# A change to a kernel

A Trainium2 kernel in Tile for eight cores. Each change is traced through the code before it is run; then its result is given, and at the end why.

## The inputs

From the reference program:

~~~python
D_MODEL = 1024
BATCH = 1
SEQ = 256
DEPTH = 1
DEC_BATCH = 1
DEC_SEQ = 1024
PAST_LEN = 128
N_ATTN_HEADS = 8
N_KV_HEADS = 2
ATTN_HEAD_DIM = 64
WINDOW = 128
ATTN_BLOCK = 128
ROPE_THETA = 10000.0
N_GLA_HEADS = 4
GLA_KEY_DIM = 64
GLA_VALUE_DIM = 128
GLA_GATE_RANK = 16
GLA_GATE_NORMALIZER = 16.0
GLA_CHUNK = 64
D_FF = 2816
EPS = 1e-6
ATTN_Q = N_ATTN_HEADS * ATTN_HEAD_DIM
ATTN_KV = N_KV_HEADS * ATTN_HEAD_DIM
GLA_QK = N_GLA_HEADS * GLA_KEY_DIM
GLA_V = N_GLA_HEADS * GLA_VALUE_DIM
MIX_WIDTH = ATTN_Q + GLA_V
IN_SPLIT_OFFSETS = [ATTN_Q, ATTN_Q + ATTN_KV, ATTN_Q + 2 * ATTN_KV, ATTN_Q + 2 * ATTN_KV + GLA_QK, ATTN_Q + 2 * ATTN_KV + 2 * GLA_QK, ATTN_Q + 2 * ATTN_KV + 2 * GLA_QK + GLA_V, ATTN_Q + 2 * ATTN_KV + 2 * GLA_QK + 2 * GLA_V, ATTN_Q + 2 * ATTN_KV + 2 * GLA_QK + 2 * GLA_V + GLA_GATE_RANK]
IN_PROJ_WIDTH = ATTN_Q + 2 * ATTN_KV + 2 * GLA_QK + 2 * GLA_V + 2 * GLA_GATE_RANK
kernel_name = 'hymba_swa_gla_macaron_encoder'
def setup_float32(seed: int = 0) -> dict:
    key = jax.random.key(0)
    ks = jax.random.split(key, 24)
    f32 = jnp.float32
    def w(k, shape, fan_in):
        return jax.random.normal(k, shape, f32) * (fan_in ** -0.5)
    def gain(k, shape):
        return 1.0 + 0.01 * jax.random.normal(k, shape, f32)
    return {
        'x_prompt': jax.random.normal(ks[0], (BATCH, SEQ, D_MODEL), f32),
        'x_sample': jax.random.normal(ks[1], (DEC_BATCH, DEC_SEQ, D_MODEL), f32),
        'norm_ffn1': gain(ks[2], (DEPTH, D_MODEL)),
        'w_ffn1_gate': w(ks[3], (DEPTH, D_MODEL, D_FF), D_MODEL),
        'w_ffn1_up': w(ks[4], (DEPTH, D_MODEL, D_FF), D_MODEL),
        'w_ffn1_down': w(ks[5], (DEPTH, D_FF, D_MODEL), D_FF),
        'norm_mix': gain(ks[6], (DEPTH, D_MODEL)),
        'w_in': w(ks[7], (DEPTH, D_MODEL, IN_PROJ_WIDTH), D_MODEL),
        'attn_sink': 0.5 * jax.random.normal(ks[8], (DEPTH, N_ATTN_HEADS), f32),
        'w_gla_decay_fwd': w(ks[9], (DEPTH, GLA_GATE_RANK, GLA_QK), GLA_GATE_RANK),
        'b_gla_decay_fwd': 0.1 * jax.random.normal(ks[10], (DEPTH, GLA_QK), f32),
        'w_gla_decay_bwd': w(ks[11], (DEPTH, GLA_GATE_RANK, GLA_QK), GLA_GATE_RANK),
        'b_gla_decay_bwd': 0.1 * jax.random.normal(ks[12], (DEPTH, GLA_QK), f32),
        'gla_out_norm': gain(ks[13], (DEPTH, GLA_VALUE_DIM)),
        'w_out': w(ks[14], (DEPTH, MIX_WIDTH, D_MODEL), MIX_WIDTH),
        'norm_ffn2': gain(ks[15], (DEPTH, D_MODEL)),
        'w_ffn2_gate': w(ks[16], (DEPTH, D_MODEL, D_FF), D_MODEL),
        'w_ffn2_up': w(ks[17], (DEPTH, D_MODEL, D_FF), D_MODEL),
        'w_ffn2_down': w(ks[18], (DEPTH, D_FF, D_MODEL), D_FF),
        'norm_final': gain(ks[19], (D_MODEL,)),
    }
def setup_float32(seed=0):
    import zlib
    import numpy as np
    out = dict(_drawn_inputs(seed))
    spreads = {}
    factors = {'norm_ffn1': 8.0,
     'norm_mix': 6.739,
     'attn_sink': 8.0,
     'b_gla_decay_fwd': 4.622,
     'b_gla_decay_bwd': 4.784,
     'gla_out_norm': 8.0,
     'norm_ffn2': 8.0,
     'norm_final': 5.676}
    for name, (base, spread) in spreads.items():
        noise = np.random.default_rng([zlib.crc32(name.encode()), seed]).standard_normal(out[name].shape)
        drawn = base * np.exp(spread * noise) if base else spread * noise
        out[name] = __import__('jax').numpy.asarray(drawn.astype(out[name].dtype))
    for name, factor in factors.items():
        out[name] = (out[name] * factor).astype(out[name].dtype)
    return out
def setup_inputs():
    return {k: jnp.asarray(v).astype(jnp.bfloat16) for k, v in setup_float32(0).items()}
~~~

## The kernel

This version passes the check below. Parts that the changes do not touch are left out, as marked.

~~~python
from contextlib import ExitStack
import numpy as np
import ml_dtypes
from concourse import bass, mybir
from concourse.libnrt import (
    PhysicalAddress,
    get_dma_mask_from_physical,
    logical_to_physical_core_id,
)
BF = mybir.dt.bfloat16
F32 = mybir.dt.float32
AF = mybir.ActivationFunctionType
OP = mybir.AluOpType
PE = mybir.EngineType.PE
# ... lines 15 to 17 left out
NT = 320
# ... lines 19 to 21 left out
BLK = ((0, 128), (128, 128), (256, 64))
# ... lines 23 to 39 left out
def _tables():
# ... lines 41 to 44 left out
    rope = np.zeros((8, 128, 2, NT), np.float32)
    amask = np.zeros((8, 128, 1024), np.float32)
    gm = np.zeros((8, 128, 6), np.float32)
    for c in range(8):
        g = c // 2
        pos = np.concatenate([256 * g + np.arange(256), 64 * g + np.arange(64)]).astype(np.float32)
# ... lines 51 to 79 left out
    up, vp = np.arange(64)[:, None], np.arange(64)[None, :]
    cst[0:64, 768:832] = ((up <= vp) * 1.0 - (up < 32)) / 16.0
    cst[0:64, 832:896] = ((up >= vp) * 1.0 - (up >= 32)) / 16.0
    cst[:, 896:897] = (u < 64) / 16.0
    cst[:, 897:898] = (u >= 64) / 16.0
    cst[0:64, 898:899] = (up < 32) / 16.0
    cst[0:64, 899:900] = (up >= 32) / 16.0
# ... lines 87 to 91 left out
def kernel(tc, ins, outs):
    nc = tc.nc
    V, S, G, T, D = nc.vector, nc.scalar, nc.gpsimd, nc.tensor, nc.sync
# ... lines 95 to 101 stand in the diff
        mask = get_dma_mask_from_physical(arm.pa.phys, pp)
        return dict(pid=pa.pnc, routing_id=pa.rid, dma_engine_mask=mask)
    def incs(arm, src, dst):
        a = logical_to_physical_core_id(src, arm.node_id_4, trn_type="TRN2")
        b = logical_to_physical_core_id(dst, arm.node_id_4, trn_type="TRN2")
        return bin(get_dma_mask_from_physical(a, b)).count("1")
    with ExitStack() as es:
# ... lines 109 to 112 left out
        def bank(name, dt=F32):
            return pb.tile([128, 512 if dt == F32 else 1024], dt, name=name, tag="b")
        def dbank(name):
            return pg.tile([128, 2, 512], F32, name=name, tag="gu")
# ... lines 117 to 119 left out
        def st(shape, dt, name, tag=None, til=None):
            a, b = ph[0], ph[0] if til is None else til
            size = int(np.prod(shape[1:])) * (4 if dt == F32 else 2)
            size = -(-size // 32) * 32
            if tag in tags:
                off = tags[tag]
            else:
                off = 0
                for o, e in sorted((o, e) for o, e, x, y in placed if x <= b and a <= y):
                    if off + size <= o:
                        break
                    off = max(off, e)
                if tag:
                    tags[tag] = off
            placed.append((off, off + size, a, b))
            return sb.tile(shape, dt, name=name, tag=name, offset=off)
        def wt(shape, dt, name, tag):
            return wk.tile(shape, dt, name=name, tag=tag)
        last_mm = [None]
        def mm(out, lhsT, rhs, start, stop):
            last_mm[0] = T.matmul(out, lhsT=lhsT, rhs=rhs, start=start, stop=stop)
        def bc(ap, n):
            return ap.unsqueeze(1).to_broadcast([ap.shape[0], n, ap.shape[1]])
        r1 = st([128, 8, NT], BF, "r1", til=9)
# ... lines 144 to 157 stand in the diff
        )
        sems = list(cc.sems)
        def pair_send(dst, src):
            sem = sems.pop()
            for arm in tc.SwitchCoreId([POOL], n=128):
                peer = dict(
                    pid=arm.pa.pnc ^ 1,
# ... lines 165 to 167 left out
                cc.remote_dma(dst, src, remote_sem=sem, **peer)
            return lambda: cc.wait_inc(sem, 16, acquire=[dst])
# ... lines 170 to 177 left out
        D.dma_start(out=cst[:, 0:128], in_=tabs["cst"][:, 0:128])
        D.dma_start(out=xp[:], in_=ins["x_prompt"][0, :, :])
        for i, nm in enumerate(("norm_ffn1", "norm_mix", "norm_ffn2", "norm_final")):
            S.dma_start(out=grow[8 * i : 8 * i + 8, :], in_=ins[nm][:].flatten().rearrange("(a b) -> a b", b=128))
        S.dma_start(out=grow[32:33, :], in_=ins["gla_out_norm"][:, :])
        FC = ((0, 2), (2, 4), (4, 6), (6, 8), (8, 10), (10, 11))
        def make_gu(i, til):
# ... lines 185 to 188 left out
            for c, (a, b) in enumerate(FC):
                for lst, nm in ((wg, "gate"), (wu, "up")):
                    src = ins[f"w_ffn{i}_{nm}"][0].rearrange("(k p) f -> p k f", p=128)
                    for kh in range(2 if i == 2 and b - a == 2 else 1):
                        ks = slice(4 * kh, 4 * kh + 4) if i == 2 and b - a == 2 else slice(0, 8)
                        loads.append((lst[c][:, ks, :], src[:, ks, a * 128 : b * 128]))
            def gate(k, f):
                c = [j for j, (a, b) in enumerate(FC) if a <= f < b][0]
# ... lines 197 to 199 left out
        def make_d(i, til):
            wd = [st([128, 1024], BF, f"w{i}d{k}", til=til) for k in range(11)]
            loads = [(wd[k][:], ins[f"w_ffn{i}_down"][0, k * 128 : k * 128 + 128, :]) for k in range(11)]
            return wd, loads
        gate1, lg1 = make_gu(1, 9)
        wd1, ld1 = make_d(1, 2)
# ... lines 206 to 213 stand in the diff
        eps = st([128, 1], F32, "eps", til=9)
# ... lines 215 to 220 stand in the diff
        D.dma_start(out=win[:, :, 0:32], in_=w_in[:, :, 2304:2336])
        D.dma_start(out=win[:, :, 32:96], in_=w_in[:, :, bass.ds(par * 64 + 512, 64)])
        D.dma_start(out=win[:, :, WGQ : WGQ + 128], in_=w_in[:, :, bass.ds(par * 128 + 768, 128)])
        D.dma_start(out=win[:, :, WGK : WGK + 128], in_=w_in[:, :, bass.ds(par * 128 + 1024, 128)])
        D.dma_start(out=win[:, :, WV : WV + 64], in_=w_in[:, :, bass.ds(par * 64 + 640, 64)])
        D.dma_start(out=win[:, :, WV + 64 : WV + 320], in_=w_in[:, :, bass.ds(par * 256 + 1280, 256)])
        D.dma_start(out=win[:, :, WQ : WQ + 256], in_=w_in[:, :, bass.ds(par * 256, 256)])
        D.dma_start(out=win[:, :, WGG : WGG + 256], in_=w_in[:, :, bass.ds(par * 256 + 1792, 256)])
        G.tensor_copy(out=win[:, :, 96:160], in_=win[:, :, 32:96])
# ... lines 230 to 259 stand in the diff
            off = (i // 2) * 512 + (i % 2) * 128
            D.dma_start(out=wout[:, i, :], in_=w_out[bass.ds(par * 256 + off, 128), :])
        late = []
        def pump(n):
            for o, i in late[:n]:
                d = D.dma_start(out=o, in_=i)
                tc.add_manual_dep(
                    d.ins,
                    last_mm[0].ins.name,
                    mybir.DependencyInfo(mybir.DependencyClass.Sync, mybir.DependencyReason.DATA),
                    reason="paced weight load",
                )
            del late[:n]
        gains = st([128, 33], F32, "gains", til=9)
        gffn1, gmix, gffn2, ggla = gains[:, 0:8], gains[:, 8:16], gains[:, 16:24], gains[:, 32:33]
# ... lines 275 to 277 left out
        for mi in range(4):
            tp = bank("tp", BF)
# ... lines 280 to 308 left out
        for f in range(11):
            gu = dbank("gu")
            for w in range(2):
                for k in range(8):
                    mm(gu[:, w, 0:NT], gate1(k, f)[w], xg[:, k, :], k == 0, k == 7)
            if f == 0:
                ss = bank("ss")
                for k in range(8):
                    mm(ss[:, 0:NT], ones[:], xq[:, k, :], k == 0, k == 7)
                R1 = rstat(ss[:, 0:NT], NT, "R1", 1.0 / 1024)
                S.preload_act_table_set("silu_and_others")
            tmp = wt([128, 2, NT], BF, "gutmp", "t1")
            V.tensor_tensor(out=tmp[:], in0=gu[:, :, 0:NT], in1=bc(R1[:], 2), op=OP.mult)
# ... lines 322 to 329 stand in the diff
        s1 = st([128, 8, NT], BF, "s1")
        xm = st([128, 8, NT], BF, "xm", til=3)
        xmq = st([128, 8, NT], BF, "xmq", til=3)
        gate2, late[:] = make_gu(2, 9)
        def down1(dn, m, ks):
            for k in ks:
                mm(dn[:, 0:NT], wd1[k][:, 128 * m : 128 * m + 128], h1[:, k, :], k == 0, k == 10)
        def down1_out(dn, m):
            S.activation(s1[:, m, :], dn[:, 0:NT], AF.Copy, scale=0.5)
            V.scalar_tensor_tensor(
                out=x1[:, m, :], in0=dn[:, 0:NT], scalar=0.5, in1=xT[:, m, :], op0=OP.mult, op1=OP.add
            )
        def recv1(a, b):
# ... lines 343 to 348 stand in the diff
        for m in range(2):
            down1(dns[m], m, range(10))
        for m in range(2):
# ... lines 352 to 354 left out
        for pi, (a, b) in enumerate(PIECES[1:], 1):
            for m in range(a, b):
                dn = bank("dn")
                down1(dn, m, range(11))
                down1_out(dn, m)
                if m in (3, 5):
                    pump(1)
            waits.append(pair_send(r1[:, a:b, :], s1[:, a:b, :]))
# ... lines 363 to 383 stand in the diff
            mm(ss[:, 0:NT], ones[:], xmq[:, k, :], k == 0, k == 7)
        R = rstat(ss[:, 0:NT], NT, "Rm", 1.0 / 1024)
        V.tensor_tensor(out=rT[0:32, :], in0=pr[0:32, 0:NT], in1=R[0:32, :], op=OP.mult)
        dq = dbank("dq")
        for j in range(2):
            for k in range(8):
                mm(dq[:, j, 0:NT], win[:, k, WQ + 128 * j : WQ + 128 * j + 128], xm[:, k, :], k == 0, k == 7)
        z01, z2 = bank("z01"), bank("z2")
        for i, (o, n) in enumerate(BLK):
            dst = z01[:, 256 * i : 256 * i + 256] if i < 2 else z2[0:64, 0:256]
            mm(dst, rT[:, o : o + n], wdec[:], True, True)
        sn = bank("sn")
        for i, (o, n) in enumerate(BLK):
# ... lines 397 to 414 left out
        S.copy(out=qraw[:], in_=dq[:, :, 0:NT])
        rn = st([128, 3], F32, "rn")
# ... lines 417 to 423 left out
        gqk = st([128, 2, NT], BF, "gqk")
        V.tensor_tensor(out=gqk[:], in0=dg[:, :, 0:NT], in1=bc(R[:], 2), op=OP.mult)
        V.tensor_tensor(out=csR[:], in0=rope[:], in1=bc(R[:], 2), op=OP.mult)
        cb = dbank("cb")
        for i, (o, n) in enumerate(BLK):
            for d in range(2):
                tri = cst[:, 512 + 128 * d : 640 + 128 * d] if i < 2 else cst[0:64, 768 + 64 * d : 832 + 64 * d]
                ext = cst[:, 896:898] if i < 2 else cst[0:64, 898:900]
                lh = la[0:n, i, 128 * d : 128 * d + 128]
                mm(cb[:, d, o : o + n], lh, tri, True, True)
                mm(cb[:, d, 320 + 2 * i : 322 + 2 * i], lh, ext, True, True)
        sc = st([128, 2, 6], F32, "sc")
        S.activation(sc[:], cb[:, :, 320:326], AF.Exp)
        e2 = wt([128, 2, NT], BF, "e2", "t1")
# ... lines 438 to 456 stand in the diff
            base, r = lg - lg % 8, lg % 8
            g, p = r // 2, r % 2
            for j in range(3):
                to = arm_peer(arm, base + 2 * ((g + 3 - j) % 4) + p)
# ... lines 461 to 471 stand in the diff
                mm(dk[:, j, 0:NT], win[:, k, w : w + 128], xm[:, k, :], k == 0, k == 7)
        pump(2)
        kt = wt([128, 2, NT], BF, "kt", "t1")
        V.tensor_tensor(out=kt[:], in0=dk[:, :, 0:NT], in1=csR[:], op=OP.mult)
# ... lines 476 to 496 stand in the diff
            lg = arm.logical
            base, r = lg - lg % 8, lg % 8
            g, p = r // 2, r % 2
            nx = arm_peer(arm, base + 2 * ((g + 1) % 4) + p)
            pvv = arm_peer(arm, base + 2 * ((g + 3) % 4) + p)
            cc.remote_dma(nk[:, 0, :], kr[:, 128:256], remote_sem=semk, **nx)
            cc.remote_dma(nk[:, 1, :], kr[:, 0:128], remote_sem=semk, **pvv)
# ... lines 504 to 542 stand in the diff
            base, r = lg - lg % 8, lg % 8
            g, p = r // 2, r % 2
            for j in range(3):
                to = arm_peer(arm, base + 2 * ((g + 3 - j) % 4) + p)
                cc.remote_dma(gr[:, j, :], gs[:], remote_sem=semg, **to)
            tot = sum(incs(arm, base + 2 * ((g + j) % 4) + p, lg) for j in (1, 2, 3))
            cc.wait_inc(semg, tot, acquire=[gr[:]])
        qp = dbank("qp")
        for j in range(2):
            mm(qp[:, j, 0:NT], cst[:, 128:256], qraw[:, j, :], True, True)
        qc = wt([128, 2, NT], BF, "qc", "t1")
# ... lines 554 to 565 stand in the diff
            ap_ = bank("ap")
            for i in range(2):
# ... lines 568 to 574 stand in the diff
                in0=ap_[:].rearrange("p (a c) -> p a c", a=2), in1=gmask, op=OP.mult,
            )
            am.append(a)
        app = bank("app")
# ... lines 579 to 585 stand in the diff
                out=amp[:].rearrange("p (h d) c -> p h d c", d=2)[:, :, d, :],
                in0=app[0:64, 0:256].rearrange("p (h d c) -> p h d c", h=2, d=2)[:, :, d, :],
                in1=bc(cst[0:64, 1024 + 128 * d : 1088 + 128 * d], 2),
                op=OP.mult,
            )
        nsink = st([128, 10], F32, "nsink")
        sinkf = st([128, 10], F32, "sinkf")
        for c in range(2):
            V.tensor_copy(out=sinkf[:, 4 * c : 4 * c + 4], in_=sinkb[:, 0:4])
        V.tensor_copy(out=sinkf[:, 8:10], in_=sinkb[:, 8:10])
        V.tensor_scalar(out=nsink[:], in0=sinkf[:], scalar1=-1.0, scalar2=None, op0=OP.mult)
        mx = st([128, 10], F32, "mx")
        nm = st([128, 10], F32, "nm")
# ... lines 599 to 612 stand in the diff
            us_ = []
# ... lines 614 to 622 stand in the diff
            ps = []
            for u, sp in units:
                V.tensor_reduce(out=mx[:, u : u + 1], in_=sp[:, 0:w], axis=mybir.AxisListType.X, op=OP.max)
                V.scalar_tensor_tensor(
                    out=nm[:, u : u + 1], in0=mx[:, u : u + 1], scalar=-0.125, in1=nsink[:, u : u + 1], op0=OP.mult, op1=OP.min
                )
                p_ = st([128, 384], BF, f"p_{u}", tag=f"p_{u % 4}")
                S.activation(p_[:, 0:w], sp[:, 0:w], AF.Exp, bias=nm[:, u : u + 1], scale=0.125, accum_out=den[:, u : u + 1])
                ps.append(p_)
            u0, u1 = units[0][0], units[-1][0] + 1
            V.tensor_tensor(out=es_[:, u0:u1], in0=nm[:, u0:u1], in1=sinkf[:, u0:u1], op=OP.add)
# ... lines 634 to 642 stand in the diff
            if i < 0:
                return nk[:, 0, :], nv[:, 0, :]
# ... lines 645 to 719 stand in the diff
                mm(sin[:, 128 * c : 128 * c + 128], diag[:, c, j, :], gr[:, j, 128 * c : 128 * c + 128], j == 0, j == 2)
        SS = {}
        for d in range(2):
            for i in range(3):
                SS[d, i] = st([128, 128], BF, f"SS{d}{i}")
                c = 2 * d + (i == 2)
                src = sin[:, 128 * c : 128 * c + 128]
                if i == 1 - d:
# ... lines 728 to 742 stand in the diff
                    rhs = am[h][:, 2 * i + d, :] if i < 2 else amp[:, 2 * h + d, :]
                    mm(og[:, h, o : o + n], gv[0:n, i, 128 * h : 128 * h + 128], rhs, first, False)
# ... lines 745 to 771 stand in the diff
        x2, xf, xfq = [], [], []
        for si, (o, n) in enumerate(SUBS):
            x2.append(x1[:, :, o : o + n])
            xf.append(st([128, 8, n], BF, f"xf_{si}", til=9))
            xfq.append(st([128, 8, n], BF, f"xfq_{si}", til=9))
        s2 = [st([128, 8, n], BF, f"s2_{i}") for i, (_, n) in enumerate(SUBS)]
        waits2 = []
        xb2 = st([128, 8, 128], BF, "xb2", til=9)
        for si, (o, n) in enumerate(SUBS):
            per = 512 // n
            for m0 in range(0, 8, per):
                op_ = bank("op_")
# ... lines 784 to 789 left out
                if m0 + per in (4, 8):
                    ms = slice(m0 + per - 4, m0 + per)
                    waits2.append(pair_send(r2[si][:, ms, :], s2[si][:, ms, :]))
# ... lines 793 to 801 left out
        V.tensor_copy(out=xb2[:], in_=x2[1])
# ... lines 803 to 852 left out
        for m0 in range(0, 8, 4):
# ... lines 854 to 863 left out
            waits.append(pair_send(r3[0][:, m0 : m0 + 4, :], s3[0][:, m0 : m0 + 4, :]))
# ... lines 865 to 870 left out
        def gather(i, n, yo):
            sem = sems.pop()
            hn = n // 2
            if i < 2:
                dst = outs[1][0].rearrange("(g t) d -> t g d", g=4)[128 * i : 128 * i + 128, :, :]
            else:
                dst = outs[0][0].rearrange("(g t) d -> t g d", g=4)
            for arm in tc.SwitchCoreId([POOL, SP], n=ARMS):
# ... lines 879 to 882 left out
                cc.remote_dma(fb[i][rows, g, :], yo[rows, :], remote_sem=sem, **arm_peer(arm, base))
                if r == 0:
                    cc.wait_inc(sem, sum(incs(arm, base + c, base) for c in range(8)), acquire=[fb[i][:]])
# ... lines 886 to 907 left out
        for h in range(2):
            hs = slice(512 * h, 512 * h + 512)
# ... lines 910 to 915 left out
            waits.append(pair_send(r3[1][:, hs], s3[1][:, hs]))
        for h in range(2):
            waits[7 + h]()
            hs = slice(512 * h, 512 * h + 512)
# ... lines 920 to 922 left out
        V.tensor_tensor(out=ssn[:, 0:1], in0=ssn[:, 0:1], in1=ssn[:, 3:4], op=OP.add)
        S.activation(rr[:, 0:1], ssn[:, 0:1], AF.Ln, bias=eps[:], scale=1.0 / 1024)
        S.activation(rr[:, 0:1], rr[:, 0:1], AF.Exp, scale=-0.5)
        V.tensor_scalar(out=yo0[:, 0:640], in0=yg[:, 0:640], scalar1=rr[:, 0:1], scalar2=None, op0=OP.mult)
        S.activation(yo0[:, 640:1024], yg[:, 640:1024], AF.Copy, scale=rr[:, 0:1])
        gather(0, 128, yo0)
~~~

## The check

Each version is built for the chip and then run in the instruction-level simulator with its race detector on. The run must end, and the outputs must be finite and agree with the reference within bounds. A version can fail by a data race, a semaphore race, a deadlock, NaN or inf, wrong values, a read of memory that it has not written, or a refusal by the build. The simulator fills memory that was never written with NaN and refuses most reads of bytes that still belong to an earlier tile. Tile gives a tile its slot at its first write; tiles of one tag take their slots in the order in which the code first writes them, while other ready work may be reordered; a deadlock over slots is found when the kernel is built. The race detector takes semaphore waits and drains, with what follows from them, as order. Queue order serves between TensorE's matmuls and transposes, except in the row-tile case below; on another engine it does not order a compute instruction's write after an earlier compute instruction's read, whatever the distance. It also counts as data races, when nothing orders them, two engines on one PSUM bank and 32-partition quadrant, reads included; two matmuls from different row tiles of one tiling mode into one bank and quadrant; and two Pool instructions in which different Q7 cores both read or both write the same 16 partitions, the cores being counted from each operand's start partition. A wait on an engine's compute instruction covers its earlier compute instructions. Most reads of SBUF or PSUM bytes last written under another tensor's name are refused, padding included.

## Change 1, to the kernel above

~~~diff
--- before.py
+++ after.py
@@ -95,7 +95,6 @@
     tabs = {k: nc.inline_tensor(a, name="tab_" + k) for k, a in _tables().items()}
     pid = D.partition_id()
     par = pid % 2
-    pid_a = S.partition_id()
     def arm_peer(arm, lg):
         pp = logical_to_physical_core_id(lg, arm.node_id_4, trn_type="TRN2")
         pa = PhysicalAddress.from_phys(pp)
@@ -144,14 +143,13 @@
         r2 = [st([128, 8, n], BF, f"r2_{i}", til=9) for i, (_, n) in enumerate(SUBS)]
         r3 = [st([128, 8, 192], BF, "r3_0", til=9), st([128, 1024], BF, "r3_1", til=9)]
         nk = st([128, 2, 128], BF, "nk", til=9)
-        nv = st([128, 2, 192], BF, "nv", til=9)
+        nv = st([128, 2, 64], BF, "nv", til=9)
         pk = st([128, 3, 64], BF, "pk", til=9)
-        pv = st([128, 3, 192], BF, "pv", til=9)
+        pv = st([128, 3, 64], BF, "pv", til=9)
         gr = st([128, 3, 512], BF, "gr", til=9)
         grd = st([128, 3, 4], F32, "grd", til=9)
         fb = [st([n, 4, 1024], BF, f"fb{i}", til=9) for i, n in enumerate((128, 128, 64))]
-        for t in (nv, pv):
-            G.memset(t[:], 0.0)
+        G.memset(pv[:], 0.0)
         shared = [r1, nk, nv, pk, pv, gr, grd, *r2, *r3, *fb]
         cc = es.enter_context(
             tc.collective(replica_groups=[list(range(8))], shared_outs=[t[:] for t in shared], sems=20)
@@ -206,8 +204,6 @@
         for o, i in lg1[:2]:
             D.dma_start(out=o, in_=i)
         D.dma_start(out=cst[:, 128:1280], in_=tabs["cst"][:, 128:1280])
-        for o, i in lg1[2:] + ld1:
-            D.dma_start(out=o, in_=i)
         ident = cst[:, 0:128]
         ones = st([128, 128], BF, "ones", til=9)
         V.memset(ones[:], 1.0)
@@ -215,6 +211,35 @@
         V.memset(eps[:], EPS)
         ln8 = st([128, 1], F32, "ln8", til=9)
         V.memset(ln8[:], float(np.log(0.125)))
+        rope = st([128, 2, NT], BF, "rope", til=9)
+        amask = st([128, 1024], BF, "amask", til=9)
+        gm = st([128, 6], F32, "gm", til=9)
+        wdec = st([128, 256], BF, "wdec", til=9)
+        sinkb = st([128, 10], BF, "sinkb", til=9)
+        gfin = st([128, 1024], BF, "gfin", til=9)
+        G.memset(wdec[:], 0.0)
+        def load_tables():
+            small, big = [], []
+            small.append((gm[:], tabs["gm"][bass.ds(pid, 1)].rearrange("a p n -> (a p) n")))
+            small.append((wdec[0:16, 0:128], ins["w_gla_decay_fwd"][0]))
+            small.append((wdec[16:32, 128:256], ins["w_gla_decay_bwd"][0]))
+            small.append((wdec[32:33, 0:128], ins["b_gla_decay_fwd"][:, :]))
+            small.append((wdec[32:33, 128:256], ins["b_gla_decay_bwd"][:, :]))
+            small.append((sinkb[:, 0:4], ins["attn_sink"][0, :].partition_broadcast(128)))
+            for u in range(2):
+                for e in range(2):
+                    h = 2 * u + e
+                    small.append((sinkb[64 * e : 64 * e + 64, 8 + u : 9 + u], ins["attn_sink"][0, h : h + 1].partition_broadcast(64)))
+            big.append((rope[:], tabs["rope"][bass.ds(pid, 1)].rearrange("a p t n -> (a p) t n")))
+            big.append((amask[:], tabs["amask"][bass.ds(pid, 1)].rearrange("a p n -> (a p) n")))
+            big.append((gfin[:], ins["norm_final"][:].partition_broadcast(128)))
+            for o, i in small + big:
+                D.dma_start(out=o, in_=i)
+        for o, i in lg1[2:]:
+            D.dma_start(out=o, in_=i)
+        load_tables()
+        for o, i in ld1:
+            D.dma_start(out=o, in_=i)
         win = st([128, 8, 1376], BF, "win", til=3)
         w_in = ins["w_in"][0].rearrange("(k p) f -> p k f", p=128)
         WK, WKS, WV, WGQ, WGK, WQ, WGG = 32, 160, 288, 608, 736, 864, 1120
@@ -230,30 +255,6 @@
         for c in range(4):
             o = 32 + 32 * ((c % 2) ^ 1)
             G.tensor_copy(out=win[:, :, WKS + 32 * c : WKS + 32 * c + 32], in_=win[:, :, o : o + 32])
-        rope = st([128, 2, NT], BF, "rope", til=9)
-        amask = st([128, 1024], BF, "amask", til=9)
-        gm = st([128, 6], F32, "gm", til=9)
-        wdec = st([128, 256], BF, "wdec", til=9)
-        sinkb = st([128, 10], BF, "sinkb", til=9)
-        gfin = st([128, 1024], BF, "gfin", til=9)
-        G.memset(wdec[:], 0.0)
-        def load_tables():
-            small, big = [], []
-            small.append((gm[:], tabs["gm"][bass.ds(pid_a, 1)].rearrange("a p n -> (a p) n")))
-            small.append((wdec[0:16, 0:128], ins["w_gla_decay_fwd"][0]))
-            small.append((wdec[16:32, 128:256], ins["w_gla_decay_bwd"][0]))
-            small.append((wdec[32:33, 0:128], ins["b_gla_decay_fwd"][:, :]))
-            small.append((wdec[32:33, 128:256], ins["b_gla_decay_bwd"][:, :]))
-            small.append((sinkb[:, 0:4], ins["attn_sink"][0, :].partition_broadcast(128)))
-            for u in range(2):
-                for e in range(2):
-                    h = 2 * u + e
-                    small.append((sinkb[64 * e : 64 * e + 64, 8 + u : 9 + u], ins["attn_sink"][0, h : h + 1].partition_broadcast(64)))
-            big.append((rope[:], tabs["rope"][bass.ds(pid_a, 1)].rearrange("a p t n -> (a p) t n")))
-            big.append((amask[:], tabs["amask"][bass.ds(pid_a, 1)].rearrange("a p n -> (a p) n")))
-            big.append((gfin[:], ins["norm_final"][:].partition_broadcast(128)))
-            for o, i in small + big:
-                S.dma_start(out=o, in_=i)
         wout = st([128, 4, 1024], BF, "wout", til=4)
         w_out = ins["w_out"][0]
         for i in range(4):
@@ -322,8 +323,6 @@
             sl = wt([128, NT], BF, "slt", "t2")
             S.activation(sl[:], tmp[:, 0, :], AF.Silu)
             V.tensor_tensor(out=h1[:, f, :], in0=tmp[:, 1, :], in1=sl[:], op=OP.mult)
-            if f == 1:
-                load_tables()
         S.preload_act_table_set("natural_log_exp_and_others")
         ph[0] = 2
         x1 = st([128, 8, NT], F32, "x1", til=9)
@@ -343,6 +342,8 @@
             for m in range(a, b):
                 V.tensor_tensor(out=x1[:, m, :], in0=x1[:, m, :], in1=r1[:, m, :], op=OP.add)
                 V.tensor_scalar(out=xm[:, m, :], in0=x1[:, m, :], scalar1=gmix[:, m : m + 1], scalar2=None, op0=OP.mult)
+        def sq1(a, b):
+            for m in range(a, b):
                 S.activation(xmq[:, m, :], x1[:, m, :], AF.Square)
         PIECES = ((0, 2), (2, 4), (4, 6), (6, 7), (7, 8))
         dns = [bank("dn"), bank("dn")]
@@ -363,21 +364,18 @@
             if pi >= 2:
                 waits[pi - 2]()
                 recv1(*PIECES[pi - 2])
+            if pi == 3:
+                sq1(0, 2)
+        sq1(2, 6)
         for pi in (3, 4):
             waits[pi]()
             recv1(*PIECES[pi])
+            sq1(*PIECES[pi])
         ph[0] = 3
         rT = st([128, NT], BF, "rT")
         G.memset(rT[:], 0.0)
         G.memset(rT[32:33, :], 1.0)
-        va = st([128, 3, 192], BF, "va")
-        G.memset(va[:], 0.0)
-        qez = st([128, 2, 2, NT], BF, "qez")
-        G.memset(qez[:], 0.0)
-        qz = st([128, 2, 2, 256], BF, "qz")
-        G.memset(qz[:], 0.0)
-        qzp = st([128, 2, 2, 64], BF, "qzp")
-        G.memset(qzp[:], 0.0)
+        va = st([128, 3, 64], BF, "va")
         pr, ss = bank("pr"), bank("ss2")
         for k in range(8):
             mm(pr[:, 0:NT], win[:, k, 0:128], xm[:, k, :], k == 0, k == 7)
@@ -438,19 +436,23 @@
         S.activation(e2[:], cb[:, :, 0:NT], AF.Exp, scale=-1.0)
         ke = st([128, 2, NT], BF, "ke")
         V.tensor_tensor(out=ke[:], in0=bc(gqk[:, 1, :], 2), in1=e2[:], op=OP.mult)
-        ks = st([128, 2, NT], BF, "ks")
-        for d in range(2):
-            for i, (o, n) in enumerate(BLK):
-                V.tensor_scalar(
-                    out=ks[:, d, o : o + n], in0=ke[:, d, o : o + n],
-                    scalar1=sc[:, d, 2 * i + 1 - d : 2 * i + 2 - d], scalar2=None, op0=OP.mult,
-                )
         dt_ = st([128, 2, 3], F32, "dt")
         scv = sc[:].rearrange("p d (a b) -> p d a b", b=2)
         V.tensor_tensor(out=dt_[:], in0=scv[:, :, :, 0], in1=scv[:, :, :, 1], op=OP.mult)
         gsd = st([128, 2, 2], F32, "gsd")
         V.tensor_tensor(out=gsd[:, :, 0:1], in0=dt_[:, :, 0:1], in1=dt_[:, :, 1:2], op=OP.mult)
         V.tensor_copy(out=gsd[:, :, 1:2], in_=dt_[:, :, 2:3])
+        dsc = st([128, 8, 128], BF, "dsc")
+        scf = st([128, 2], F32, "scf")
+        for d in range(2):
+            V.tensor_tensor(out=scf[:, d : d + 1], in0=sc[:, d, 2 * d + 1 - d : 2 * d + 2 - d], in1=dt_[:, d, 1 - d : 2 - d], op=OP.mult)
+        for i in range(3):
+            for d in range(2):
+                V.tensor_scalar(
+                    out=dsc[:, 2 * i + d, :], in0=ident, scalar1=sc[:, d, 2 * i + 1 - d : 2 * i + 2 - d], scalar2=None, op0=OP.mult
+                )
+        for d in range(2):
+            V.tensor_scalar(out=dsc[:, 6 + d, :], in0=ident, scalar1=scf[:, d : d + 1], scalar2=None, op0=OP.mult)
         semd = sems.pop()
         for arm in tc.SwitchCoreId([POOL], n=ARMS):
             lg = arm.logical
@@ -461,11 +463,31 @@
                 cc.remote_dma(grd[:, j, :], gsd[:].rearrange("p a b -> p (a b)"), remote_sem=semd, **to)
             tot = sum(incs(arm, base + 2 * ((g + j) % 4) + p, lg) for j in (1, 2, 3))
             cc.wait_inc(semd, tot, acquire=[grd[:]])
+        C = st([128, 4, 3], F32, "C")
+        grv = grd[:].rearrange("p j c -> p c j")
+        for d in range(2):
+            order = (2, 1, 0) if d == 0 else (0, 1, 2)
+            q2 = slice(2 * d, 2 * d + 2)
+            V.tensor_copy(out=C[:, q2, order[0]], in_=gm[:, 3 * d + order[0] : 3 * d + order[0] + 1].to_broadcast([128, 2]))
+            V.tensor_scalar(
+                out=C[:, q2, order[1]], in0=grv[:, q2, order[0]],
+                scalar1=gm[:, 3 * d + order[1] : 3 * d + order[1] + 1], scalar2=None, op0=OP.mult,
+            )
+            V.scalar_tensor_tensor(
+                out=C[:, q2, order[2]], in0=grv[:, q2, order[0]], scalar=gm[:, 3 * d + order[2] : 3 * d + order[2] + 1],
+                in1=grv[:, q2, order[1]], op0=OP.mult, op1=OP.mult,
+            )
+        diag = st([128, 4, 3, 128], BF, "diag")
+        for c in range(4):
+            for j in range(3):
+                G.tensor_scalar(out=diag[:, c, j, :], in0=ident, scalar1=C[:, c, j : j + 1], scalar2=None, op0=OP.mult)
+        kd = st([128, 2], F32, "kd")
+        V.tensor_tensor(out=kd[:, 0:1], in0=sc[:, 0, 2:3], in1=dt_[:, 0, 0:1], op=OP.mult)
+        V.tensor_tensor(out=kd[:, 1:2], in0=sc[:, 1, 1:2], in1=dt_[:, 1, 1:2], op=OP.mult)
         e1 = wt([128, 2, NT], BF, "e1", "t1")
         S.activation(e1[:], cb[:, :, 0:NT], AF.Exp, bias=ln8[:])
-        for e in range(2):
-            sl_ = slice(64 * e, 64 * e + 64)
-            V.tensor_tensor(out=qez[sl_, :, e, :], in0=bc(gqk[sl_, 0, :], 2), in1=e1[sl_, :, :], op=OP.mult)
+        qe = st([128, 2, NT], BF, "qe")
+        V.tensor_tensor(out=qe[:], in0=bc(gqk[:, 0, :], 2), in1=e1[:], op=OP.mult)
         dk = dbank("dk")
         for j, w in ((0, WK), (1, WKS)):
             for k in range(8):
@@ -476,21 +498,23 @@
         kr = st([128, NT], BF, "kr")
         V.tensor_tensor(out=kr[:], in0=kt[:, 0, :], in1=kt[:, 1, :], op=OP.add)
         gv = st([128, 3, 256], BF, "gv")
-        ktp = bank("ktp", BF)
-        kn = st([128, 6, 128], BF, "kn")
+        kn = st([128, 8, 128], BF, "kn")
         for i, (o, n) in enumerate(BLK):
             dvi = bank("dvi")
             for k in range(8):
                 mm(dvi[0:n, 0:320], xm[:, k, o : o + n], win[:, k, WV : WV + 320], k == 0, k == 7)
-            V.tensor_scalar(out=va[0:n, i, 64:128], in0=dvi[0:n, 0:64], scalar1=rn[0:n, i : i + 1], scalar2=None, op0=OP.mult)
+            V.tensor_scalar(out=va[0:n, i, :], in0=dvi[0:n, 0:64], scalar1=rn[0:n, i : i + 1], scalar2=None, op0=OP.mult)
             S.activation(gv[0:n, i, :], dvi[0:n, 64:320], AF.Copy, scale=rn[0:n, i : i + 1])
             if i == 0:
-                for i2, (o2, n2) in enumerate(BLK):
-                    for d in range(2):
-                        c = (2 * i2 + d) * 128
-                        T.transpose(ktp[0:n2, c : c + 128], ks[:, d, o2 : o2 + n2], ident)
-                S.copy(out=kn[:, 0:4, :].rearrange("p a b -> p (a b)"), in_=ktp[:, 0:512])
-                V.tensor_copy(out=kn[0:64, 4:6, :].rearrange("p a b -> p (a b)"), in_=ktp[0:64, 512:768])
+                ktp = dbank("ktp")
+                for c in range(8):
+                    i2, d = (c // 2, c % 2) if c < 6 else (c - 6, c - 6)
+                    pos = (0, 1, 2, 3, 6, 7, 4, 5)[c]
+                    o2, n2 = BLK[i2]
+                    mm(ktp[0:n2, pos // 4, 128 * (pos % 4) : 128 * (pos % 4) + 128], ke[:, d, o2 : o2 + n2], dsc[:, c, :], True, True)
+                S.copy(out=kn[:, 0:4, :].rearrange("p a b -> p (a b)"), in_=ktp[:, 0, :])
+                V.tensor_copy(out=kn[:, 4:6, :].rearrange("p a b -> p (a b)"), in_=ktp[:, 1, 0:256])
+                S.copy(out=kn[0:64, 6:8, :].rearrange("p a b -> p (a b)"), in_=ktp[0:64, 1, 256:512])
         pump(2)
         semk = sems.pop()
         for arm in tc.SwitchCoreId([POOL], n=ARMS):
@@ -504,39 +528,36 @@
             for j in range(3):
                 to = arm_peer(arm, base + 2 * ((g + 3 - j) % 4) + p)
                 cc.remote_dma(pk[:, j, :], kr[:, 256:320], remote_sem=semk, **to)
-            cc.remote_dma(nv[:, 0, 64:128], va[:, 1, 64:128], remote_sem=semk, **nx)
-            cc.remote_dma(nv[:, 1, 64:128], va[:, 0, 64:128], remote_sem=semk, **pvv)
+            cc.remote_dma(nv[:, 0, :], va[:, 1, :], remote_sem=semk, **nx)
+            cc.remote_dma(nv[:, 1, :], va[:, 0, :], remote_sem=semk, **pvv)
             for j in range(3):
                 to = arm_peer(arm, base + 2 * ((g + 3 - j) % 4) + p)
-                cc.remote_dma(pv[0:64, j, 64:128], va[0:64, 2, 64:128], remote_sem=semk, **to)
+                cc.remote_dma(pv[0:64, j, :], va[0:64, 2, :], remote_sem=semk, **to)
             tot = 0
             for j in (1, 2, 3):
                 src = base + 2 * ((g + j) % 4) + p
                 tot += (2 if j == 2 else 4) * incs(arm, src, lg)
             cc.wait_inc(semk, tot, acquire=[nk[:], nv[:], pk[:], pv[:]])
         us, up = bank("us"), bank("up")
-        for i, (o, n) in enumerate(BLK):
-            for d in range(2):
-                dst = us[:, (2 * i + d) * 128 : (2 * i + d) * 128 + 128] if i < 2 else up[:, d * 128 : d * 128 + 128]
-                for h in range(2):
+        def ustate(dst, parts):
+            for h in range(2):
+                for x, (c, i) in enumerate(parts):
+                    n = BLK[i][1]
                     mm(
-                        dst[64 * h : 64 * h + 64, :], kn[0:n, 2 * i + d, 64 * h : 64 * h + 64],
-                        gv[0:n, i, 128 * h : 128 * h + 128], True, True,
+                        dst[64 * h : 64 * h + 64, :], kn[0:n, c, 64 * h : 64 * h + 64],
+                        gv[0:n, i, 128 * h : 128 * h + 128], x == 0, x == len(parts) - 1,
                     )
+        ustate(us[:, 0:128], ((4, 0), (2, 1)))
+        ustate(us[:, 256:384], ((5, 1), (1, 0)))
+        ustate(us[:, 128:256], ((6, 2),))
+        ustate(us[:, 384:512], ((7, 2),))
+        ustate(up[:, 0:128], ((0, 0),))
+        ustate(up[:, 128:256], ((3, 1),))
         gs = st([128, 512], BF, "gs")
+        S.copy(out=gs[:], in_=us[:])
         Us = st([128, 2, 128], F32, "Us")
-        gsv = gs[:].rearrange("p (d q c) -> p d q c", d=2, q=2)
-        S.copy(out=gsv[:, :, 1, :], in_=up[:, 0:256].rearrange("p (d c) -> p d c", d=2))
-        S.activation(Us[:, 0, :], us[:, 0:128], AF.Copy, scale=sc[:, 0, 2:3])
-        S.activation(Us[:, 1, :], us[:, 384:512], AF.Copy, scale=sc[:, 1, 1:2])
-        for d in range(2):
-            f = 0 if d == 0 else 3
-            l = 2 if d == 0 else 1
-            t = wt([128, 128], F32, "ulast", "t3")
-            V.tensor_copy(out=t[:], in_=us[:, 128 * l : 128 * l + 128])
-            V.scalar_tensor_tensor(
-                out=gsv[:, d, 0, :], in0=us[:, 128 * f : 128 * f + 128], scalar=dt_[:, d, 1 - d : 2 - d], in1=t[:], op0=OP.mult, op1=OP.add
-            )
+        S.activation(Us[:, 0, :], up[:, 0:128], AF.Copy, scale=sc[:, 0, 2:3])
+        S.activation(Us[:, 1, :], up[:, 128:256], AF.Copy, scale=sc[:, 1, 1:2])
         semg = sems.pop()
         for arm in tc.SwitchCoreId([POOL], n=ARMS):
             lg = arm.logical
@@ -554,12 +575,8 @@
         V.tensor_tensor(out=qc[:], in0=qraw[:], in1=bc(csR[:, 0, :], 2), op=OP.mult)
         qs = wt([128, 2, NT], BF, "qs", "t1")
         V.tensor_tensor(out=qs[:], in0=qp[:, :, 0:NT], in1=bc(csR[:, 1, :], 2), op=OP.mult)
-        for e in range(2):
-            sl_ = slice(64 * e, 64 * e + 64)
-            V.tensor_tensor(out=qz[sl_, :, e, :], in0=qc[sl_, :, 0:256], in1=qs[sl_, :, 0:256], op=OP.add)
-        for e in range(2):
-            sl_ = slice(64 * e, 64 * e + 64)
-            V.tensor_tensor(out=qzp[sl_, :, e, :], in0=qc[sl_, :, 256:320], in1=qs[sl_, :, 256:320], op=OP.add)
+        qr = st([128, 2, NT], BF, "qr")
+        V.tensor_tensor(out=qr[:], in0=qc[:], in1=qs[:], op=OP.add)
         am = []
         gmask = bc(cst[:, 1024:1280], 2)
         for h in range(2):
@@ -568,7 +585,9 @@
                 for d in range(2):
                     c = (2 * i + d) * 128
                     o = 128 * i
-                    mm(ap_[:, c : c + 128], ke[:, d, o : o + 128], qez[:, d, h, o : o + 128], True, True)
+                    mm(
+                        ap_[:, c : c + 128], ke[64 * h : 64 * h + 64, d, o : o + 128], qe[64 * h : 64 * h + 64, d, o : o + 128], True, True
+                    )
             a = st([128, 4, 128], BF, f"am{h}")
             V.tensor_tensor(
                 out=a[:].rearrange("p (a b) c -> p a (b c)", a=2),
@@ -579,7 +598,9 @@
         for h in range(2):
             for d in range(2):
                 c = (2 * h + d) * 64
-                mm(app[0:64, c : c + 64], ke[:, d, 256:320], qez[:, d, h, 256:320], True, True)
+                mm(
+                    app[0:64, c : c + 64], ke[64 * h : 64 * h + 64, d, 256:320], qe[64 * h : 64 * h + 64, d, 256:320], True, True
+                )
         amp = st([64, 4, 64], BF, "amp")
         for d in range(2):
             V.tensor_tensor(
@@ -599,14 +620,18 @@
         den = st([128, 10], F32, "den")
         rden = st([128, 10], F32, "rden")
         es_ = st([128, 10], F32, "es_")
-        def scores(b):
+        def scores(b, hs):
             us_ = []
-            for h in range(4):
+            for h in hs:
+                e64 = slice(64 * (h % 2), 64 * (h % 2) + 64)
                 sp = bank("sp")
                 mm(sp[:, 0:384], ident, amask[:, 384 * b : 384 * b + 384], True, False)
                 order = [1, 2, 0] if b == 0 else [0, 1, 2]
                 for x, j in enumerate(order):
-                    mm(sp[:, 128 * j : 128 * j + 128], qz[:, h // 2, h % 2, 128 * b : 128 * b + 128], kpiece(b, j)[0], False, x == 2)
+                    mm(
+                        sp[:, 128 * j : 128 * j + 128], qr[e64, h // 2, 128 * b : 128 * b + 128], kpiece(b, j)[0][e64, :],
+                        False, x == 2,
+                    )
                 us_.append((4 * b + h, sp))
             return us_
         def pscores():
@@ -614,9 +639,11 @@
             for hp in range(2):
                 sp = bank("sp")
                 mm(sp[:, 0:256], ident, amask[:, 768:1024], True, False)
-                for s in range(4):
-                    rhs = kr[:, 256:320] if s == 0 else pk[:, s - 1, :]
-                    mm(sp[:, 64 * s : 64 * s + 64], qzp[:, hp, :, :].rearrange("p e t -> p (e t)"), rhs, False, s == 3)
+                for e in range(2):
+                    e64 = slice(64 * e, 64 * e + 64)
+                    for s in range(4):
+                        rhs = kr[e64, 256:320] if s == 0 else pk[e64, s - 1, :]
+                        mm(sp[e64, 64 * s : 64 * s + 64], qr[e64, hp, 256:320], rhs, False, s == 3)
                 us_.append((8 + hp, sp))
             return us_
         def softmax(units, w):
@@ -634,9 +661,12 @@
             S.activation(es_[:, u0:u1], es_[:, u0:u1], AF.Exp)
             V.tensor_tensor(out=den[:, u0:u1], in0=den[:, u0:u1], in1=es_[:, u0:u1], op=OP.add)
             V.reciprocal(rden[:, u0:u1], den[:, u0:u1])
+            out = []
             for (u, _), p_ in zip(units, ps):
-                V.tensor_scalar(out=p_[:, 0:w], in0=p_[:, 0:w], scalar1=rden[:, u : u + 1], scalar2=None, op0=OP.mult)
-            return ps
+                rd = st([128, 128], BF, f"rd_{u}", tag=f"rd_{u % 4}")
+                V.tensor_scalar(out=rd[:], in0=ident, scalar1=rden[:, u : u + 1], scalar2=None, op0=OP.mult)
+                out.append((p_, rd))
+            return out
         omix = [st([128, NT], BF, f"omix{i}", til=4) for i in range(4)]
         def kpiece(b, j):
             i = b - 1 + j
@@ -645,75 +675,63 @@
             if i > 1:
                 return nk[:, 1, :], nv[:, 1, :]
             return kr[:, 128 * i : 128 * i + 128], va[:, i, :]
-        def attend(b, ps):
+        def probs(b, hs, ps):
             pts = []
-            for h in range(4):
-                tp = bank("ptp", BF)
+            for h, (p_, rd) in zip(hs, ps):
+                tp = bank("ptp")
                 for j in range(3):
-                    T.transpose(tp[:, 128 * j : 128 * j + 128], ps[h][:, 128 * j : 128 * j + 128], ident)
+                    mm(tp[:, 128 * j : 128 * j + 128], p_[:, 128 * j : 128 * j + 128], rd[:], True, True)
                 pt = st([128, 384], BF, f"pt{b}{h}", tag=f"pt{h}")
                 if h % 2 == 0:
                     S.copy(out=pt[:], in_=tp[:, 0:384])
                 else:
                     V.tensor_copy(out=pt[:], in_=tp[:, 0:384])
                 pts.append(pt)
-            for hp in range(2):
-                x = 0
-                for e in range(2):
-                    for j in range(3):
-                        vv = kpiece(b, j)[1]
-                        lh = vv[:, 64:192] if e == 0 else vv[:, 0:128]
-                        mm(oT[:, hp, 128 * b : 128 * b + 128], lh, pts[2 * hp + e][:, 128 * j : 128 * j + 128], x == 0, x == 5)
-                        x += 1
-                S.copy(out=omix[hp][:, 128 * b : 128 * b + 128], in_=oT[:, hp, 128 * b : 128 * b + 128])
+            return pts
+        def attend(b, hp, pts):
+            for e in range(2):
+                for j in range(3):
+                    mm(
+                        oT[64 * e : 64 * e + 64, hp, 128 * b : 128 * b + 128], kpiece(b, j)[1],
+                        pts[e][:, 128 * j : 128 * j + 128], j == 0, j == 2,
+                    )
+            S.copy(out=omix[hp][:, 128 * b : 128 * b + 128], in_=oT[:, hp, 128 * b : 128 * b + 128])
         def pattend(ps):
             for hp in range(2):
-                tp = bank("ptp", BF)
+                p_, rd = ps[hp]
+                tp = bank("ptp")
                 for s in range(4):
-                    T.transpose(tp[0:64, 128 * s : 128 * s + 128], ps[hp][:, 64 * s : 64 * s + 64], ident)
+                    mm(tp[0:64, 128 * s : 128 * s + 128], p_[:, 64 * s : 64 * s + 64], rd[:], True, True)
                 pt = st([64, 512], BF, f"ptq{hp}")
-                V.tensor_copy(out=pt[:], in_=tp[0:64, 0:512])
-                x = 0
+                if hp == 0:
+                    V.tensor_copy(out=pt[:], in_=tp[0:64, 0:512])
+                else:
+                    S.copy(out=pt[:], in_=tp[0:64, 0:512])
                 for e in range(2):
                     for s in range(4):
                         vv = va[0:64, 2, :] if s == 0 else pv[0:64, s - 1, :]
-                        lh = vv[:, 64:192] if e == 0 else vv[:, 0:128]
-                        mm(oT[:, hp, 256:320], lh, pt[:, 128 * s + 64 * e : 128 * s + 64 * e + 64], x == 0, x == 7)
-                        x += 1
+                        mm(
+                            oT[64 * e : 64 * e + 64, hp, 256:320], vv, pt[:, 128 * s + 64 * e : 128 * s + 64 * e + 64], s == 0, s == 3
+                        )
                 S.copy(out=omix[hp][:, 256:320], in_=oT[:, hp, 256:320])
         dgg = dbank("dgg")
         for j in range(2):
             for k in range(8):
                 mm(dgg[:, j, 0:NT], win[:, k, WGG + 128 * j : WGG + 128 * j + 128], xm[:, k, :], k == 0, k == 7)
-        sc0 = scores(0)
-        ps0 = softmax(sc0, 384)
-        pump(2)
-        C = st([128, 4, 3], F32, "C")
-        grv = grd[:].rearrange("p j c -> p c j")
-        for d in range(2):
-            order = (2, 1, 0) if d == 0 else (0, 1, 2)
-            q2 = slice(2 * d, 2 * d + 2)
-            V.tensor_copy(out=C[:, q2, order[0]], in_=gm[:, 3 * d + order[0] : 3 * d + order[0] + 1].to_broadcast([128, 2]))
-            V.tensor_scalar(
-                out=C[:, q2, order[1]], in0=grv[:, q2, order[0]],
-                scalar1=gm[:, 3 * d + order[1] : 3 * d + order[1] + 1], scalar2=None, op0=OP.mult,
-            )
-            V.scalar_tensor_tensor(
-                out=C[:, q2, order[2]], in0=grv[:, q2, order[0]], scalar=gm[:, 3 * d + order[2] : 3 * d + order[2] + 1],
-                in1=grv[:, q2, order[1]], op0=OP.mult, op1=OP.mult,
-            )
-        diag = st([128, 4, 3, 128], BF, "diag")
-        for c in range(4):
-            for j in range(3):
-                V.tensor_scalar(out=diag[:, c, j, :], in0=ident, scalar1=C[:, c, j : j + 1], scalar2=None, op0=OP.mult)
-        kd = st([128, 2], F32, "kd")
-        V.tensor_tensor(out=kd[:, 0:1], in0=sc[:, 0, 2:3], in1=dt_[:, 0, 0:1], op=OP.mult)
-        V.tensor_tensor(out=kd[:, 1:2], in0=sc[:, 1, 1:2], in1=dt_[:, 1, 1:2], op=OP.mult)
         ggr = st([128, 2, NT], BF, "ggr")
         V.tensor_tensor(out=ggr[:], in0=dgg[:, :, 0:NT], in1=bc(R[:], 2), op=OP.mult)
         sg = st([128, 2, NT], BF, "sg")
         gt = st([128, 2, NT], F32, "gt")
         V.tensor_scalar(out=sg[:], in0=ggr[:], scalar1=-60.0, scalar2=None, op0=OP.max)
+        S.activation(gt[:], sg[:], AF.Exp, scale=-1.0)
+        S.activation(gt[:], gt[:], AF.Ln, bias=1.0)
+        gtb = st([128, 2, NT], BF, "gtb")
+        S.activation(gtb[:], gt[:], AF.Exp, scale=-1.0)
+        V.tensor_tensor(out=sg[:], in0=ggr[:], in1=gtb[:], op=OP.mult)
+        sc1 = scores(1, range(4))
+        ps1 = softmax(sc1[0:2], 384)
+        ps1 += softmax(sc1[2:4], 384)
+        pump(2)
         sin = bank("sin")
         for c in range(4):
             for j in range(3):
@@ -728,15 +746,9 @@
                     V.scalar_tensor_tensor(out=SS[d, i][:], in0=src, scalar=kd[:, d : d + 1], in1=Us[:, d, :], op0=OP.mult, op1=OP.add)
                 else:
                     S.activation(SS[d, i][:], src, AF.Copy, scale=sc[:, d, 2 * i + d : 2 * i + d + 1])
-        S.activation(gt[:], sg[:], AF.Exp, scale=-1.0)
-        S.activation(gt[:], gt[:], AF.Ln, bias=1.0)
-        S.activation(gt[:], gt[:], AF.Exp, scale=-1.0)
-        V.scalar_tensor_tensor(out=sg[:], in0=ggr[:], scalar=ggla, in1=gt[:], op0=OP.mult, op1=OP.mult)
-        oT = dbank("oT")
-        attend(0, ps0)
-        pump(2)
         og = dbank("og")
         for h in range(2):
+            h64 = slice(64 * h, 64 * h + 64)
             first = True
             for i, (o, n) in enumerate(BLK):
                 for d in range(2):
@@ -745,27 +757,38 @@
                     first = False
             for i, (o, n) in enumerate(BLK):
                 for d in range(2):
-                    mm(og[:, h, o : o + n], SS[d, i][:], qez[:, d, h, o : o + n], False, i == 2 and d == 1)
-        sc1 = scores(1)
+                    mm(og[:, h, o : o + n], SS[d, i][h64, :], qe[h64, d, o : o + n], False, i == 2 and d == 1)
         osq = st([128, 2, NT], BF, "osq")
+        gt2 = st([128, 2, NT], BF, "gt2")
+        psc = pscores()
+        oT = dbank("oT")
+        pt1 = probs(1, (0, 1), ps1[0:2])
+        attend(1, 0, pt1)
         S.activation(osq[:], og[:, :, 0:NT], AF.Square)
-        ps1 = softmax(sc1, 384)
-        gt2 = st([128, 2, NT], BF, "gt2")
-        V.tensor_tensor(out=gt2[:], in0=og[:, :, 0:NT], in1=sg[:], op=OP.mult)
+        psp = softmax(psc, 256)
+        V.scalar_tensor_tensor(out=gt2[:], in0=og[:, :, 0:NT], scalar=ggla, in1=sg[:], op0=OP.mult, op1=OP.mult)
         pump(2)
-        gln = st([128, 2, NT], F32, "gln")
+        pt1 = probs(1, (2, 3), ps1[2:4])
+        attend(1, 1, pt1)
+        sc0 = scores(0, (0, 1))
+        gln = st([128, 2, NT], BF, "gln")
+        glt = st([128, 2, NT], F32, "glt")
         gss = dbank("gss")
         for h in range(2):
             mm(gss[:, h, 0:NT], ones[:], osq[:, h, :], True, True)
-        S.activation(gln[:], gss[:, :, 0:NT], AF.Ln, bias=eps[:], scale=1.0 / 128)
-        S.activation(gln[:], gln[:], AF.Exp, scale=-0.5)
+        S.activation(glt[:], gss[:, :, 0:NT], AF.Ln, bias=eps[:], scale=1.0 / 128)
+        S.activation(gln[:], glt[:], AF.Exp, scale=-0.5)
         for h in range(2):
             V.tensor_tensor(out=omix[2 + h][:], in0=gt2[:, h, :], in1=gln[:, h, :], op=OP.mult)
-        attend(1, ps1)
+        ps0 = softmax(sc0, 384)
+        pattend(psp)
+        sc0 = scores(0, (2, 3))
+        ps0 += softmax(sc0, 384)
         pump(2)
-        scp = pscores()
-        psp = softmax(scp, 256)
-        pattend(psp)
+        pt0 = probs(0, (0, 1), ps0[0:2])
+        attend(0, 0, pt0)
+        pt0 = probs(0, (2, 3), ps0[2:4])
+        attend(0, 1, pt0)
         ph[0] = 4
         wd2, ld2 = make_d(2, 9)
         late.extend(ld2)
~~~

### Trace

1. Hunks in order.
 - `pid_a` goes; `load_tables` moves up and issues from `D`.
 - `nv`, `pv` and `va` shrink to 64 columns, and `nv` loses its memset.
 - `sq1` splits the squares from `recv1`.
 - `qez`, `qz`, `qzp` and their memsets go, replaced by `qe` and `qr`.
 - `ks` goes; `dsc` and `scf` come, and `ktp` becomes a `dbank` of matmuls into `kn` [128,8,128].
 - `C`, `diag` (now on Pool) and `kd` move up.
 - `ustate` accumulates state sums in `us`/`up`.
 - `ap_`, `app`, scores and `og` use 64-partition operands.
 - Softmax returns `(p_, rd)`, with new tags `rd_0..3`.
 - `attend`/`pattend` write `oT` by 64-partition halves.
 - The block order becomes 1, pair, 0.

2. Table loads. `G.memset(wdec[:], 0.0)` still precedes the four DMAs into `wdec`, and Tile orders them through the tile. `pid` is the `D` register and the DMAs are on `D`. No operand changes otherwise. Closed.

3. Squares. Is any column of `xmq` read unwritten, or `x1` squared before its `recv1`? At pi=2 `recv1(0,2)` is traced, at pi=3 `recv1(2,4)` and then `sq1(0,2)`, at pi=4 `recv1(4,6)`; `sq1(2,6)` follows. Pieces 3 and 4 give (6,7) and (7,8), each after its own `recv1`. All eight columns are covered once.

4. Remote receives. `nv[:, 0, :]` and `nv[:, 1, :]` are written whole from full-height `va` blocks 1 and 0, both filled for n=128. `pv[0:64, j, :]` is sent whole, and the upper half is memset. `va[64:128, 2]` is never written, but readers take `va[0:64, 2, :]`. The number of DMAs per receiver is unchanged, so `tot` still holds.

5. `ktp` mapping. The positions are (0,1,2,3,6,7,4,5). c=0 goes to slot 0, block 0 d=0. c=4 goes to bank 1 columns 256..383, 64 partitions. c=6 goes to slot 4, block 0 d=0; c=7 goes to slot 5, block 1 d=1. `kn[:, 4:6]` therefore reads 128 written partitions, and `kn[0:64, 6:8]` reads 64. `dsc[6]` uses `scf[0]` = sc[0,1]·dt[0,1] and `dsc[7]` uses sc[1,2]·dt[1,0], the products that the removed `ulast` code formed. All lhsT slices start at partition 0 with K=128. Closed.

6. `ustate`. us[:,0:128] takes (4,0) then (2,1), with start on the first and stop on the second, per half h. The h halves are quadrants 0-1 and 2-3. Does a later start in bank `us` harm an earlier group? By the Trainium skill's PSUM page, a first matmul clears bits and not data, and each group is finished before the next begins in that quadrant. K=64 blocks use rows 0..63 only. Values stay.

7. Pool `diag`: SBUF in and out, legal on that engine. Each `diag` instruction on Pool works on partitions 0..127 from the same start, so each core keeps its own partitions. `C` is complete after `grd` arrives. Closed.

8. `ap_`. For h=0 the operands are `ke[0:64...]`, rows 0..63; for h=1 rows 64..127. `ap_ = bank("ap")` stands inside the h loop, so each row tile has a bank of its own. This closes for the big blocks.

9. `app`. Here `app = bank("app")` stands before `for h in range(2)`. By hand: h=0 d=0 writes app[0:64, 0:64] from rows 0..63; h=0 d=1 writes app[0:64, 64:128] from rows 0..63; h=1 d=0 writes app[0:64, 128:192] from `ke[64:128, 0, 256:320]`, rows 64..127; h=1 d=1 writes app[0:64, 192:256], rows 64..127. K=64 and M=64 in all four, so one tiling mode with row tiles 0 and 64, output quadrants 0 and 1, one bank. Is something between h=0 d=1 and h=1 d=0 that orders them? No instruction on another engine reads `app` until the `amp` multiplies, after all four. Columns are disjoint, but that is not what decides it: Tile gives these two TensorE matmuls queue order only, so no wait comes from there either. The PSUM page says different row tiles may not access one bank at the same time and that software must synchronise them; queue order is the only relation here and the check does not take it across row tiles. The old code used the full `ke[:, d, 256:320]` with zero-padded `qez`, K=128, hence a single row tile. This is a data race.

10. `og`. Bank h of the dbank takes K=128 products for i=0,1, then `gv[0:64, 2, ...]` with `amp`, rows 0..63, M=128. For h=1 the following `SS[d, i][h64, :]` and `qe[h64, ...]` use rows 64..127, M=128, the same bank and all quadrants. The same question as for `app` arises, and again no other engine touches the bank between. A second instance, later in the program; for h=0 both are on rows 0..63.

11. Scores. Each `sp` bank takes one h: the K=128 mask product, then rows of one half only. In `pscores`, e=0 writes sp[0:64] from rows 0..63 and e=1 writes sp[64:128] from rows 64..127: different quadrants. `oT[64e..]` products have K=128, or K=64 on rows 0..63 for both e. None of these conflicts.

12. Slot cycle. `p_8` has tag `p_0`, and softmax(sc0) writes `p_0` before `pattend(psp)` in the text. Can pattend run while `p_0` waits? The matmuls in it that read `p_8` need `p_8`, `rd_8` and a bank, and none of these depends on `p_0`. Two `sp` banks are held meanwhile, while the four-way `scores(1, range(4))` already needs at least four banks or earlier releases. The pool's size is on an unprinted line; the printed lines show no cycle. For `gu`: `og` ends at `gt2`, before `gss` needs a slot.

13. Weighing. The `app` pair is met first and no schedule supplies a wait, since nothing printed forces one between row tiles 0 and 64; `og` at h=1 repeats it. The `p_0` tag order is only a possibility and its reader is independent. The forecast is a data race on the `app` bank.

Verdict before the run: it fails with a data race (chance of passing: 4 in 100).

### Result

The version failed with a data race.

~~~text
concourse.bass_interp.WorkerRaceCondition: Worker process crashed during simulation: 1 (exit code 1), 2 (exit code 1), 3 (exit code 1), 4 (exit code 1), 6 (exit code 1), 7 (exit code 1), 8 (exit code 1)
Worker 1 raised bass_rust.PsumBankConflict: PSUM bank conflict (core 0): PE WRITE(app_4078) and the earlier PE WRITE(app_4078) both use PSUM bank 5, partitions 0-31, and nothing orders them: the earlier instruction is PE instruction #920 and engine PE is only synchronized with PE instructions through #888. PSUM collision: two Tensor Engine matmuls from different row tiles (stationary operands at SBUF partitions 0 and 64, tiling mode 64x64) write the same PSUM bank quadrant (partitions 0-63 and 0-63) without ordering. The PE array runs different row tiles of one tiling mode concurrently; on trn [cut]
Prior Instruction I-4080 :  PE Matmult out=[dt.float32@app_4078_set+64:[[512, 64], [1, 64]]] in=[dt.bfloat16@qe_2036_set+576:[[640, 64], [1, 64]], dt.bfloat16@ke_1479_set+576:[[640, 64], [1, 64]]] start_tensor_calc=True stop_tensor_calc=True tile_size=(64, 64) tile_position=(0, 0) ldweights=False  layer=timed_kernel
Current Instruction I-4081 :  PE Matmult out=[dt.float32@app_4078_set+128:[[512, 64], [1, 64]]] in=[dt.bfloat16@qe_2036_set+41216:[[640, 64], [1, 64]], dt.bfloat16@ke_1479_set+41216:[[640, 64], [1, 64]]] start_tensor_calc=True stop_tensor_calc=True tile_size=(64, 64) tile_position=(64, 0) ldweights=False  layer=timed_kernel
Prior Instruction Traceback:
File "kernel.py", line 601, in kernel
mm(
File "kernel.py", line 139, in mm
last_mm[0] = T.matmul(out, lhsT=lhsT, rhs=rhs, start=start, stop=stop)
~~~

## Trying a fix

Step 9 of the trace found this fault: I-4080 at `tile_position=(0, 0)` is the product for h=0, d=1, and I-4081 at (64, 0) is that for h=1, d=0, both in bank 5 of `app_4078`. Step 10 found the same slip in `og` at h=1; both are mended.

~~~diff
--- before.py
+++ after.py
@@ -499,4 +499,5 @@
         V.tensor_tensor(out=kr[:], in0=kt[:, 0, :], in1=kt[:, 1, :], op=OP.add)
         gv = st([128, 3, 256], BF, "gv")
+        V.memset(gv[64:128, 2, :], 0.0)
         kn = st([128, 8, 128], BF, "kn")
         for i, (o, n) in enumerate(BLK):
@@ -595,17 +596,17 @@
             )
             am.append(a)
-        app = bank("app")
+        amp = st([128, 4, 64], BF, "amp")
+        V.memset(amp[64:128, :, :], 0.0)
         for h in range(2):
+            app = bank("app")
             for d in range(2):
-                c = (2 * h + d) * 64
+                c = d * 64
                 mm(
                     app[0:64, c : c + 64], ke[64 * h : 64 * h + 64, d, 256:320], qe[64 * h : 64 * h + 64, d, 256:320], True, True
                 )
-        amp = st([64, 4, 64], BF, "amp")
-        for d in range(2):
             V.tensor_tensor(
-                out=amp[:].rearrange("p (h d) c -> p h d c", d=2)[:, :, d, :],
-                in0=app[0:64, 0:256].rearrange("p (h d c) -> p h d c", h=2, d=2)[:, :, d, :],
-                in1=bc(cst[0:64, 1024 + 128 * d : 1088 + 128 * d], 2),
+                out=amp[0:64, 2 * h : 2 * h + 2, :],
+                in0=app[0:64, 0:128].rearrange("p (d c) -> p d c", d=2),
+                in1=cst[0:64, 1024:1280].rearrange("p (d c) -> p d c", d=2)[:, :, 0:64],
                 op=OP.mult,
             )
@@ -754,5 +755,5 @@
                 for d in range(2):
                     rhs = am[h][:, 2 * i + d, :] if i < 2 else amp[:, 2 * h + d, :]
-                    mm(og[:, h, o : o + n], gv[0:n, i, 128 * h : 128 * h + 128], rhs, first, False)
+                    mm(og[:, h, o : o + n], gv[:, i, 128 * h : 128 * h + 128], rhs, first, False)
                     first = False
             for i, (o, n) in enumerate(BLK):
~~~

Each `app` bank now holds one row tile. In `og`, the products of `gv` and `amp` all take 128 rows, so only the `SS` products run in 64-row mode, from one row tile per bank; the padded rows are zero on both sides, so no NaN enters. `amp` keeps its bytes per partition. The risks are one more turn of the bank tag, and a later fault that the crash hid. The build passed the slot order before, which makes a deadlock unlikely. Chance of passing: 80 in 100.

The patched version passed the check.

The run confirms that the `app` race is gone (the patched version was not run on a chip) and that the hunks pass together; none was tested alone, so neither the need for the `og` hunk nor each memset is proven. The patch cures the fault by placement, adding no wait for it. It costs a second `app` bank and two small memsets, and gives up the 64-row operands of the block-2 products of `gv` and `amp`. The printed code shows no other bank in which both row halves write one quadrant; left-out lines cannot be judged.

## Why change 1 failed

The deciding rule is in the check's text, the message and the Trainium skill's PSUM page: TensorE queue order does not keep matmuls of different row tiles of one tiling mode apart in one bank and quadrant, so software must synchronise them there. Before the change, zero-padded `qez` made these products K=128, hence one row tile.

The hazard is real on a chip: the PSUM page reports error 1004 for such writes at four or more fp32 columns, and these have 64. This kernel was not run on one.

The trace in hindsight. Step 9 decided the case and holds: it named the very pair. Step 10's second fault, `og` at h=1, was not reported, because the simulation stopped first; by the same rule it is likely real. The patched version lacks it, as its block-2 products there are K=128, so no run tested it alone. Step 12 rested on an unprinted pool size; the failing build reached the simulator, so no slot cycle was found, and the patched version keeps that order and passed.

To carry over. When zero-padded K=128 matmul operands are replaced by 64-partition halves, check every PSUM bank written by both halves: products of one tiling mode from rows 0 and 64 need separate banks, different output quadrants, or a real wait or an explicit drain between them, since TensorE queue order does not serve across row tiles.
